# A change to a kernel

A Trainium2 kernel in Tile for eight cores. Each change is traced through the code before it is run; then its result is given, and at the end why.

## The inputs

From the reference program:

~~~python
D_MODEL = 1024
BATCH = 1
SEQ = 256
DEPTH = 2
MIX_WIDTH = D_MODEL
DN_HEAD_DIM = 128
DN_WIDTH = D_MODEL // 2
DN_HEADS = DN_WIDTH // DN_HEAD_DIM
SB_HEAD_DIM = 64
SB_WIDTH = MIX_WIDTH - DN_WIDTH
SB_HEADS = SB_WIDTH // SB_HEAD_DIM
CONV_K = 4
CHUNK = 64
SB_BLOCK = 128
D_FF = 2816
N_EXPERTS = 8
TOP_K = 2
D_FF_EXPERT = 3584
N_DENSE = (DEPTH + 1) // 2
N_MOE = DEPTH // 2
EPS = 1e-6
IN_SPLITS = (DN_WIDTH, DN_WIDTH, DN_WIDTH, DN_WIDTH, DN_HEADS, DN_HEADS, SB_WIDTH, SB_WIDTH, SB_WIDTH)
P_IN = sum(IN_SPLITS)
kernel_name = "hybrid_deltanet_stickbreaking_moe"
_drawn_inputs = setup_float32
def setup_float32(seed: int = 0) -> dict:
    key = jax.random.key(0)
    ks = jax.random.split(key, 19)
    def normal(k, shape, scale):
        return jax.random.normal(k, shape, jnp.float32) * scale
    def gain(k, shape):
        return 1.0 + 0.05 * jax.random.normal(k, shape, jnp.float32)
    x = normal(ks[0], (BATCH, SEQ, D_MODEL), 1.0)
    norm_mix_pre = gain(ks[1], (DEPTH, D_MODEL))
    norm_mix_post = gain(ks[2], (DEPTH, D_MODEL))
    norm_ffn_pre = gain(ks[3], (DEPTH, D_MODEL))
    norm_ffn_post = gain(ks[4], (DEPTH, D_MODEL))
    w_in = normal(ks[5], (DEPTH, D_MODEL, P_IN), D_MODEL ** -0.5)
    conv_w = normal(ks[6], (DEPTH, CONV_K, 3 * DN_WIDTH), CONV_K ** -0.5)
    dn_a_log = jnp.log(jax.random.uniform(ks[7], (DEPTH, DN_HEADS), jnp.float32, 1.0, 16.0))
    dt = jnp.exp(jax.random.uniform(ks[8], (DEPTH, DN_HEADS), jnp.float32, math.log(1e-3), math.log(1e-1)))
    dn_dt_bias = dt + jnp.log(-jnp.expm1(-dt))
    dn_norm_w = gain(ks[9], (DEPTH, DN_HEAD_DIM))
    sb_norm_w = gain(ks[10], (DEPTH, SB_HEAD_DIM))
    w_out = normal(ks[11], (DEPTH, MIX_WIDTH, D_MODEL), MIX_WIDTH ** -0.5)
    ffn_w_gate = normal(ks[12], (N_DENSE, D_MODEL, D_FF), D_MODEL ** -0.5)
    ffn_w_up = normal(ks[13], (N_DENSE, D_MODEL, D_FF), D_MODEL ** -0.5)
    ffn_w_down = normal(ks[14], (N_DENSE, D_FF, D_MODEL), D_FF ** -0.5)
    router_w = normal(ks[15], (N_MOE, D_MODEL, N_EXPERTS), D_MODEL ** -0.5)
    moe_w_gate = normal(ks[16], (N_MOE, N_EXPERTS, D_MODEL, D_FF_EXPERT), D_MODEL ** -0.5)
    moe_w_up = normal(ks[17], (N_MOE, N_EXPERTS, D_MODEL, D_FF_EXPERT), D_MODEL ** -0.5)
    moe_w_down = normal(ks[18], (N_MOE, N_EXPERTS, D_FF_EXPERT, D_MODEL), D_FF_EXPERT ** -0.5)
    return {"x": x, "norm_mix_pre": norm_mix_pre, "norm_mix_post": norm_mix_post,
            "norm_ffn_pre": norm_ffn_pre, "norm_ffn_post": norm_ffn_post, "w_in": w_in,
            "conv_w": conv_w, "dn_a_log": dn_a_log, "dn_dt_bias": dn_dt_bias, "dn_norm_w": dn_norm_w,
            "sb_norm_w": sb_norm_w, "w_out": w_out, "ffn_w_gate": ffn_w_gate, "ffn_w_up": ffn_w_up,
            "ffn_w_down": ffn_w_down, "router_w": router_w, "moe_w_gate": moe_w_gate,
            "moe_w_up": moe_w_up, "moe_w_down": moe_w_down}
def setup_float32(seed=0):
    import zlib
    import numpy as np
    out = dict(_drawn_inputs(seed))
    spreads = {}
    factors = {}
    for name, (base, spread) in spreads.items():
        noise = np.random.default_rng([zlib.crc32(name.encode()), seed]).standard_normal(out[name].shape)
        drawn = base * np.exp(spread * noise) if base else spread * noise
        out[name] = __import__('jax').numpy.asarray(drawn.astype(out[name].dtype))
    for name, factor in factors.items():
        out[name] = (out[name] * factor).astype(out[name].dtype)
    return out
def setup_inputs():
    return {k: jnp.asarray(v).astype(jnp.bfloat16) for k, v in setup_float32(0).items()}
~~~

## The kernel

This version passes the check below. Parts that the changes do not touch are left out, as marked.

~~~python
import math
from concourse import mybir
import concourse.bass as bass
from concourse.kernels.custom_comms.mesh import tile_mesh_einops_device
A = mybir.AluOpType
F = mybir.ActivationFunctionType
BF = mybir.dt.bfloat16
HF = mybir.dt.float16
FP = mybir.dt.float32
I32 = mybir.dt.int32
SYNC = mybir.DependencyInfo(mybir.DependencyClass.Sync, mybir.DependencyReason.DATA)
MESH = ("core_a", "core_b", "hbm")
GROUPS = [list(range(8))]
T = 256
D = 1024
NEG = -30000.0
EPS = 1e-6
FF = 3584
HSCALE = 1.0 / 16.0
def input_shard_spec():
    return {
        "ffn_w_gate": (None, None, MESH),
        "ffn_w_up": (None, None, MESH),
        "ffn_w_down": (None, MESH, None),
        "moe_w_gate": (None, MESH, None, None),
        "moe_w_up": (None, MESH, None, None),
        "moe_w_down": (None, MESH, None, None),
    }
class Kernel:
    def __init__(self, tc, ins, outs):
        self.tc, self.nc, self.ins, self.out = tc, tc.nc, ins, outs[0]
        self.uid = 0
    def nm(self, base):
        self.uid += 1
        return f"{base}_{self.uid}"
    TAGS = {
# ... lines 37 to 40 left out
    def sb(self, tag, shape, dt, pool=None):
        return (pool or self.mix).tile(shape, dt, name=self.nm(tag), tag=self.TAGS.get(tag, tag) if pool is None else tag)
    def ps(self, shape=(128, 512), dt=FP):
        return self.psum.tile(list(shape), dt, name=self.nm("ps"), tag="ps")
    def mm(self, out, lhsT, rhs, start, stop):
        return self.nc.tensor.matmul(out, lhsT, rhs, start=start, stop=stop)
    def warm(self, n, rhs):
        k, cols = rhs.partition_size(), rhs.free_size()
        for _ in range(n):
            self.mm(self.scr[:, 0:cols], self.ident16[0:k], rhs, True, True)
    def act(self, out, in_, func, **kw):
        return self.nc.scalar.activation(out=out, in_=in_, func=func, **kw)
    def tt(self, out, a, b, op, eng=None):
        return (eng or self.nc.vector).tensor_tensor(out=out, in0=a, in1=b, op=op)
    def ts(self, out, a, s1, s2, op0, op1=None, eng=None):
        kw = dict(out=out, in0=a, scalar1=s1, scalar2=s2, op0=op0)
        if op1 is not None:
            kw["op1"] = op1
        return (eng or self.nc.vector).tensor_scalar(**kw)
    def stt(self, out, a, s, b, op0, op1):
        return self.nc.vector.scalar_tensor_tensor(out=out, in0=a, scalar=s, in1=b, op0=op0, op1=op1)
    def cp(self, out, in_, eng=None):
        return (eng or self.nc.vector).tensor_copy(out=out, in_=in_)
    def a2a(self, out, in_):
        tile_mesh_einops_device(self.tc, out, in_, rearrange="R p S f -> S p R f", replica_groups=GROUPS)
    def ag(self, out, in_):
        tile_mesh_einops_device(self.tc, out, in_, repeat="R p f -> S p R f", replica_groups=GROUPS)
    def queue_moe(self):
        wg, wu, wd = (self.ins[k][0, 0] for k in ("moe_w_gate", "moe_w_up", "moe_w_down"))
        q = []
        half = FF // 2
        for h in range(2):
            for k in range(8):
                for dst, src in ((self.mg, wg), (self.mu, wu)):
                    t = dst[k][h]
                    if t is not None:
                        q.append((lambda t=t: t[:], src[k * 128:(k + 1) * 128, h * half:(h + 1) * half]))
        self.pref = q
        self.md = []
    def put_up(self, ap):
        k = self.late_up.pop(0)
        self.mu[k][1] = ap
        self.pref.append((lambda: ap, self.ins["moe_w_up"][0, 0][k * 128:(k + 1) * 128, FF // 2:]))
    def put_down(self, ap):
        k = len(self.md)
        self.md.append(ap)
        self.pref.append((lambda: ap, self.ins["moe_w_down"][0, 0][k * 128:(k + 1) * 128, :]))
    def slots(self, tags, ups, downs):
        half = FF // 2
        ts = [self.big.tile([128, half * ups + 1024 * downs], BF, name=self.nm("slot"), tag=t) for t in tags]
        for t in ts:
            for i in range(ups):
                self.put_up(t[:, half * i:half * i + half])
        for t in ts:
            for i in range(downs):
                self.put_down(t[:, half * ups + 1024 * i:half * ups + 1024 * i + 1024])
    def queue_late(self, pool):
        for i in range(len(self.late_up)):
            self.put_up(pool.tile([128, FF // 2], BF, name=f"mul{i}")[:])
        self.slots(("wout",), 0, 8)
        for i in range(28 - len(self.md)):
            self.put_down(pool.tile([128, 1024], BF, name=f"md{i}")[:])
    def prefetch(self, n, anchor=None):
        for _ in range(min(n, len(self.pref))):
            dst, src = self.pref.pop(0)
            i = self.nc.sync.dma_start(out=dst(), in_=src)
            if anchor is not None:
                self.tc.add_manual_dep(i.ins, anchor.ins.name, SYNC, reason="prefetch pacing")
    def load_win(self, l):
        nc, big = self.nc, self.big
        w = big.tile([128, 8, 578], BF, name=f"win{l}", tag="win")
        src = self.ins["w_in"][l].rearrange("(k p) n -> p k n", p=128)
# ... lines 113 to 125 left out
    def load_wout(self, l, anchor=None):
        w = self.big.tile([128, 8, 1024], BF, name=f"wout{l}", tag="wout")
        src = self.ins["w_out"][l]
        for o in (0, 64):
            d = self.nc.sync.dma_start(out=w[o:o + 64], in_=src[8 * o:8 * o + 512, :].rearrange("(r p) n -> p r n", p=64))
            if anchor is not None:
                self.tc.add_manual_dep(d.ins, anchor.ins.name, SYNC, reason="prefetch pacing")
        return w
    def constants(self):
        nc, c = self.nc, self.const
        g = nc.gpsimd
        def t(name, n, dt):
            return c.tile([128, n], dt, name=name, tag=name)
        self.ones = t("ones", 128, BF)
# ... lines 140 to 146 left out
        def sel(out, in_, cmp, fill, step=1, base=0, cm=-1, pat=None):
            g.affine_select(out=out, in_=in_, pattern=pat or [[step, 128]], compare_op=cmp, fill=fill, base=base,
                            channel_multiplier=cm)
        self.identf = t("identf", 128, FP)
        sel(self.identf[:], onef[:], A.is_equal, 0.0)
        self.ident = t("ident", 128, BF)
        g.tensor_copy(out=self.ident[:], in_=self.identf[:])
        self.ident16 = t("ident16", 128, HF)
# ... lines 155 to 187 left out
    def params(self):
        nc, ins = self.nc, self.ins
        prn = self.const.tile([64, 128], BF, name="prn", tag="prn")
# ... lines 191 to 193 left out
        ad = self.const.tile([128, 2, 8], BF, name="ad", tag="ad")
# ... lines 195 to 197 left out
        self.prm = self.const.tile([128, 96], FP, name="prmT", tag="prmT")
        pt = self.ps((128, 1024), BF)
        nc.tensor.transpose(pt[:, 0:64], prn[:], self.ident[0:64, 0:64])
        self.cp(self.prm[:, 0:64], pt[:, 0:64])
    def params2(self):
        nc, ins = self.nc, self.ins
        prm = self.const.tile([128, 128], BF, name="prm", tag="prm")
        nc.gpsimd.memset(prm[:], 0.0)
        s = nc.sync
        p, h = self.pid_s, self.pid_s // 2
        cw = ins["conv_w"].rearrange("l j n -> (l j) n")
# ... lines 209 to 215 left out
    def params3(self, prm):
        nc = self.nc
        pt = self.ps((128, 1024), BF)
        nc.tensor.transpose(pt[:, 0:32], prm[0:32, :], self.ident[0:32, 0:32])
        self.cp(self.prm[:, 64:96], pt[:, 0:32])
        self.ad = self.const.tile([128, 2, 2], FP, name="adc", tag="adc")
        hg = self.pid_g // 2
        for l in range(2):
            nc.gpsimd.tensor_copy(out=self.ad[:, :, l:l + 1], in_=self.ad8[:, :, bass.ds(hg + 4 * l, 1)])
        self.negA = self.const.tile([128, 2], FP, name="negA", tag="negA")
        self.act(self.negA[:], self.ad[:, 0, :], F.Exp)
        self.ts(self.negA[:], self.negA[:], -1.0, None, A.mult)
        self.diag = [self.make_diag(0, None)]
    def make_diag(self, l, eng):
        dq = self.const.tile([128, 4, 128], BF, name=f"dq{l}", tag=f"dq{l}")
        dk = self.const.tile([128, 4, 128], BF, name=f"dk{l}", tag=f"dk{l}")
        dv = self.const.tile([64, 4, 64], BF, name=f"dv{l}", tag=f"dv{l}")
        r = 4 * l
        for t, n, o in ((dk, 128, 72), (dq, 128, 64), (dv, 64, 80)):
            for j in range(4):
                self.ts(t[:, j, :], self.ident[0:n, 0:n], self.prm[0:n, o + r + j:o + r + j + 1], None, A.mult, eng=eng)
        return dq, dk, dv
    def rsqrt(self, out, in_, scale=1.0, post=None):
        t = self.sb("rsq%d" % in_.free_size(), [128, in_.free_size()], FP)
        n = in_.partition_size()
        self.act(t[0:n], in_, F.Ln, bias=self.eps[0:n, 0:1], scale=scale)
        return self.act(out, t[0:n], F.Exp, scale=-0.5)
    def colnorm(self, y):
        sq = self.sb("nsq", [128, 8, 32], BF)
        self.act(sq[:], y, F.Square)
        p = self.ps()
        for c in range(8):
            self.mm(p[:, 0:32], self.ones[:], sq[:, c, :], c == 0, c == 7)
        if self.scr is not None:
            self.warm(5, sq[:].rearrange("p c t -> p (c t)"))
        r = self.sb("nr", [128, 32], FP)
        self.rsqrt(r[:], p[:, 0:32], scale=1.0 / D)
        return r
    def wvec(self, row):
        return self.prm[:, row:row + 8].unsqueeze(2).to_broadcast([128, 8, 32])
    def residual(self, y, l, row):
        r = self.colnorm(y)
        yw = self.sb("yw", [128, 8, 32], FP)
        self.tt(yw[:], y, self.wvec(row + 8 * l), A.mult)
        self.tt(yw[:], yw[:], r[:].unsqueeze(1).to_broadcast([128, 8, 32]), A.mult)
        self.tt(self.x[:], self.x[:], yw[:], A.add)
    def prenorm(self, l, row, pool=None):
        r = self.colnorm(self.x[:])
        xw = self.sb("xw", [128, 8, 32], FP)
        self.tt(xw[:], self.x[:], self.wvec(row + 8 * l), A.mult)
        h = self.sb("hs", [128, 8, 32], HF, pool)
        self.tt(h[:], xw[:], r[:].unsqueeze(1).to_broadcast([128, 8, 32]), A.mult)
        return h
    def residual_prenorm(self, *a):
        with self.tc.manual_schedule(engines={mybir.EngineType.DVE}):
            return self.residual_prenorm_body(*a)
    def residual_prenorm_body(self, y, l, row, l2, row2, pool=None):
        b3 = [128, 8, 32]
        def colsum(p, src):
            for c in range(8):
                self.mm(p, self.ones[:], src[:, c, :], c == 0, c == 7)
        sy = self.sb("nsq", b3, BF)
        self.act(sy[:], y, F.Square)
        p = self.ps()
        pA, pB, pC = self.ps(), self.ps(), self.ps()
        sx = self.sb("nsx", b3, BF)
        self.act(sx[:], self.x[:], F.Square)
        yw = self.sb("yw", b3, FP)
        self.tt(yw[:], y, self.wvec(row + 8 * l), A.mult)
        colsum(p[:, 0:32], sy)
        colsum(pA[:, 0:32], sx)
        sw = self.sb("nsw", b3, BF)
        self.act(sw[:], yw[:], F.Square)
        xy = self.sb("nxy", b3, BF)
        self.stt(xy[:], yw[:], 2.0, self.x[:], A.mult, A.mult)
        colsum(pC[:, 0:32], sw)
        colsum(pB[:, 0:32], xy)
        self.warm(3, sw[:].rearrange("p c t -> p (c t)"))
        xw2 = self.sb("xw2", b3, FP)
        self.tt(xw2[:], self.x[:], self.wvec(row2 + 8 * l2), A.mult)
        yw2 = self.sb("yw2", b3, FP)
        self.tt(yw2[:], yw[:], self.wvec(row2 + 8 * l2), A.mult)
        r = self.sb("nr", [128, 32], FP)
        self.rsqrt(r[:], p[:, 0:32], scale=1.0 / D)
        t = self.sb("nt", [128, 32], FP)
        rb = r[:].unsqueeze(1).to_broadcast(b3)
        self.tt(t[:], r[:], pC[:, 0:32], A.mult)
        self.tt(t[:], t[:], pB[:, 0:32], A.add)
        self.tt(t[:], t[:], r[:], A.mult)
        self.tt(t[:], t[:], pA[:, 0:32], A.add)
        self.ts(t[:], t[:], 0.0, None, A.max)
        self.tt(yw2[:], yw2[:], rb, A.mult)
        self.tt(xw2[:], xw2[:], yw2[:], A.add)
        r2 = self.sb("nr2", [128, 32], FP)
        self.rsqrt(r2[:], t[:], scale=1.0 / D)
        h = self.sb("hs", b3, HF, pool)
        self.tt(h[:], xw2[:], r2[:].unsqueeze(1).to_broadcast(b3), A.mult)
        yr = self.sb("yr", b3, FP)
        self.tt(yr[:], yw[:], rb, A.mult, eng=self.nc.gpsimd)
        self.tt(self.x[:], self.x[:], yr[:], A.add, eng=self.nc.gpsimd)
        return h
    def gather_h(self, h):
        hr = self.sb("hr", [128, 8, 8, 32], HF)
        self.warm(10, h[:].rearrange("p c t -> p (c t)"))
        self.ag(hr[:].rearrange("p r c t -> p r (c t)"), h[:].rearrange("p c t -> p (c t)"))
        return (lambda c: hr[:, :, c, :]), hr
    def relayout(self, hr, pool=None):
        hc = self.sb("hc", [128, 8, 8, 32], HF, pool)
        v = hr[:].rearrange("p r c t -> p c r t")
        self.cp(hc[:, 0:5], v[:, 0:5])
        self.act(hc[:, 5:8], v[:, 5:8], F.Copy)
        return hc[:].rearrange("p c r t -> p c (r t)")
    def mixer(self, *a):
        E = mybir.EngineType
        with self.tc.manual_schedule(engines={E.PE, E.DVE}):
            return self.mixer_body(*a)
    def mixer_body(self, l, w, hmov, hstat, loads):
        nc, mm = self.nc, self.mm
        V, S, G = nc.vector, nc.scalar, nc.gpsimd
        dq, dk, dv = self.diag[l]
        def bc2(m):
            return m[:].unsqueeze(1).to_broadcast([128, 2, 128])
        def v2(ap):
            return ap.rearrange("p (b n) -> p b n", b=2)
        def tok(ap):
            return ap.rearrange("p (s t) -> p s t", s=8)
        def proj(out, off):
            for c in range(8):
                last = mm(out, w[:, c, off:off + 128], hmov(c), c == 0, c == 7)
            return last
        send = self.sb("send", [128, 8, 2, 32], FP)
        G.memset(send[64:128, :, 1, :], 0.0)
# ... lines 348 to 350 left out
        G.memset(cv[:, 0:4], 0.0)
        def sig(n, tag, shape):
            e = self.sb(tag, shape, FP)
            def step(i, src=None):
                if i == 0:
                    self.act(e[:], src, F.Exp, scale=-1.0)
                elif i == 1:
                    self.act(e[:], e[:], F.Ln, bias=1.0)
                else:
                    return self.act(e[:], e[:], F.Exp, scale=-1.0)
            return e, step
# ... lines 362 to 465 left out
        P = self.sb("P1", [128, 2, 128], HF)
        self.tt(P[:], Nd[:], bc2(self.ident16), A.add, eng=G)
        pvz = self.scrpool.tile([128, 512], FP, name=self.nm("pvz"), tag="scr")
# ... lines 469 to 491 left out
        def level(n, parts, evac):
            out = self.sb(f"lv{n}", [128, 2, parts[0]], HF)
            for b in range(2):
                p = self.ps()
                parts[1](b, p)
                evac[b](out[:, b], p[:, 0:parts[0]])
            return out
        def lv1(b, p):
            mm(p[:, 0:128], Md[:, b], Nd[:, b], True, True)
            mm(p[:, 128:256], Nd[:, b], Md[:, b], True, True)
# ... lines 502 to 510 left out
        R = self.sb("R", [128, 2, 192], HF)
# ... lines 512 to 521 left out
        def lv2(b, p):
            N2, M2 = L1[:, b, 0:128], L1[:, b, 128:256]
            mm(p[:, 0:128], M2, N2, True, True)
            mm(p[:, 128:256], N2, M2, True, True)
            mm(p[:, 256:384], M2, P[:, b], True, False)
            mm(p[:, 256:384], self.ident16[:], P[:, b], False, True)
# ... lines 528 to 543 left out
        def lv3(b, p):
            N4, M4, P2 = L2[:, b, 0:128], L2[:, b, 128:256], L2[:, b, 256:384]
            mm(p[:, 0:128], N4, M4, True, True)
            mm(p[:, 128:256], M4, P2, True, False)
            mm(p[:, 128:256], self.ident16[:], P2, False, True)
# ... lines 549 to 578 left out
        def lv4(b, p):
            M8, P3 = L3[:, b, 0:128], L3[:, b, 128:256]
            mm(p[:, 0:128], M8, P3, True, False)
            mm(p[:, 0:128], self.ident16[:], P3, False, True)
        X = level(4, (128, lv4), evs)
        mm(psq[:, 0:256], self.ones[:], sqq[:], True, True)
        W = self.sb("W", [128, 384], HF)
        self.act(W[:], pr[:, 0:384], F.Exp, scale=-1.0)
        def lv5(b, p):
            mm(p[:, 0:128], Mo[:, b], X[:, b], True, True)
            mm(p[:, 128:256], X[:, b], Mo[:, b], True, True)
            mm(p[:, 256:448], X[:, b], R[:, b], True, True)
# ... lines 591 to 600 left out
        pb = self.ps()
        mm(pb[64:128, 0:256], svn[:, 0, :], W[:, 0:256], True, False)
        mm(pb[64:128, 128:256], svn[:, 1, :], W[:, 256:384], False, True)
        def lv6(b, p):
            EN, EM, R1 = L5[:, b, 0:128], L5[:, b, 128:256], L5[:, b, 256:448]
            mm(p[:, 0:128], EM, EN, True, True)
            mm(p[:, 128:320], EN, R1, True, False)
            mm(p[:, 128:320], self.ident16[:], R1, False, True)
        L6 = level(6, (320, lv6), evs)
        self.stt(zw[:], pvz[64:128, 0:256], self.prm[64:128, 90 + l:91 + l], ez[:], A.mult, A.mult)
        pA = self.ps()
# ... lines 612 to 635 left out
        def out(n):
            b, hh = n // 2, n % 2
            r = slice(64 * hh, 64 * hh + 64)
            o = po[0:64, 64 * hh:64 * hh + 64]
            q = slice(0, 64 + 64 * hh)
            mm(o, vn[q, b, :], aT[q, b, 64 * hh:64 * hh + 64], True, n == 0)
            if n:
                mm(o, S16s[n - 1][:], qd[:, 64 * n:64 * n + 64], False, True)
        def tk(ap):
            return ap.rearrange("p (s t) -> p s t", s=4)
        def finish(b):
            sl = slice(128 * b, 128 * b + 128)
            self.act(osq[0:64, sl], po[0:64, 0:128], F.Square)
            self.tt(send[0:64, 4 * b:4 * b + 4, 0, :], tk(po[0:64, 0:128]), tk(zw[:, sl]), A.mult)
            pos = self.ps()
            mm(pos[0:64, 0:128], self.ones[0:64, 0:64], osq[0:64, sl], True, True)
            self.act(send[0:64, 4 * b:4 * b + 4, 1, :], tk(pos[0:64, 0:128]), F.Copy)
        for n in range(4):
# ... lines 654 to 665 left out
            if n < 3:
# ... lines 667 to 672 left out
                if n == 0:
                    self.cp(S16[:], pS[:, 0:64])
                    self.cp(Sn[:], pS[:, 0:64])
                else:
                    gl = eB[:, 64 * n + 63:64 * n + 64]
                    self.stt(S16[:], S32[:], gl, pS[:, 0:64], A.mult, A.add)
                    if n < 2:
                        self.stt(Sn[:], S32[:], gl, pS[:, 0:64], A.mult, A.add)
                S32 = Sn
                S16s.append(S16)
            if n < 2:
                sl = slice(128 * n, 128 * n + 128)
                self.stt(aT[:, n], pA[:, sl], sc[:, 2, n:n + 1], Di[:, sl], A.mult, A.mult)
            if n == 0:
                self.act(osq[64:128], pb[64:128, 0:256], F.Square)
                mm(pb[64:128, 256:512], self.ones[64:128, 0:64], osq[64:128], True, True)
                rb = self.sb("rb", [128, 256], FP)
                t = self.sb("rbt", [128, 256], FP)
                self.act(t[64:128], pb[64:128, 256:512], F.Ln, bias=self.eps[64:128, 0:1], scale=1.0 / 64)
                self.act(rb[64:128], t[64:128], F.Exp, scale=-0.5)
            if n == 1:
                finish(0)
                self.stt(send[64:128, :, 0, :], tok(pb[64:128, 0:256]), self.prm[64:128, 88 + l:89 + l], tok(rb[64:128]), A.mult, A.mult)
            if n == 3:
                out(3)
                finish(1)
        self.scr = self.scrpool.tile([128, 512], FP, name=self.nm("scr"), tag="scr")
        self.warm(9, osq[:])
        return send
    def outproj(self, l, send, w):
        recv = self.sb("recv", [128, 8, 2, 32], FP)
        self.a2a(recv[:].rearrange("p r a t -> p r (a t)"), send[:].rearrange("p s a t -> p s (a t)"))
        ss = self.sb("oss", [64, 4, 32], FP)
        r5 = recv[0:64].rearrange("p (j e) a t -> p j e a t", e=2)
        self.anchor = self.tt(ss[:], r5[:, :, 0, 1, :], r5[:, :, 1, 1, :], A.add)
        rs = self.sb("ors", [64, 4, 32], FP)
        lt = self.sb("olt", [64, 128], FP)
        self.act(lt[:], ss[:].rearrange("p j t -> p (j t)"), F.Ln, bias=self.eps[0:64, 0:1], scale=1.0 / 128)
        self.act(rs[:].rearrange("p j t -> p (j t)"), lt[:], F.Exp, scale=-0.5)
        pm = self.sb("pm", [128, 8, 32], HF)
        self.act(pm[64:128], recv[64:128, :, 0, :], F.Copy)
        p5 = pm[0:64].rearrange("p (j e) t -> p j e t", e=2)
        for e in range(2):
            self.tt(p5[:, :, e, :], r5[:, :, e, 0, :], rs[:], A.mult)
        py = self.ps()
        for c in range(8):
            for r in range(8):
                self.mm(py[:, 32 * c:32 * c + 32], w[:, r, 128 * c:128 * c + 128], pm[:, r, :], r == 0, r == 7)
        return py[:, 0:256].rearrange("p (c t) -> p c t", c=8)
    def ffn(self, wg, wu, wd, hmov, started):
        nc = self.nc
        nc.scalar.preload_act_table_set("silu_and_others")
        hid = self.sb("hid", [128, 3, 256], HF)
        for j in range(3):
            n = 128 if j < 2 else 96
            p = self.ps()
            for i, w in ((0, wg), (1, wu)):
                for c in range(8):
                    last = self.mm(p[0:n, 256 * i:256 * i + 256], w[:, c, 128 * j:128 * j + n], hmov(c), c == 0, c == 7)
                    if started is not None:
                        started(last)
                        started = None
            sg = self.sb("sg", [128, 256], FP)
            self.act(sg[0:n], p[0:n, 0:256], F.Silu)
            self.stt(hid[0:n, j, :], p[0:n, 256:512], HSCALE, sg[0:n], A.mult, A.mult)
        nc.scalar.preload_act_table_set("natural_log_exp_and_others")
        part = self.sb("part", [128, 8, 8, 32], HF)
        for c in range(8):
            p = self.ps()
            for j in range(3):
                n = 128 if j < 2 else 96
                self.mm(p[:, 0:256], wd[0:n, j, 128 * c:128 * c + 128], hid[0:n, j, :], j == 0, j == 2)
            i_ = p[:, 0:256].rearrange("p (s t) -> p s t", s=8)
            if c % 2:
                self.act(part[:, :, c, :], i_, F.Copy)
            else:
                self.cp(part[:, :, c, :], i_)
        return part
    def reduce_scatter(self, part, rr, scale, pool=None):
        self.a2a(rr, part)
        if self.scr is not None:
            self.warm(10, part[:, 7, :])
        p = self.ps()
        ident = self.ident16 if scale == 1.0 else self.id16s
        for r in range(8):
            last = self.mm(p[:, 0:256], ident[:], rr[:, r], r == 0, r == 7)
        self.anchor = last
        return p[:, 0:256].rearrange("p (c t) -> p c t", c=8)
    def moe(self, *a):
        E = mybir.EngineType
        with self.tc.manual_schedule(engines={E.PE, E.DVE}):
            return self.moe_body(*a)
    def moe_body(self, h, pool, psum):
        nc, tc, mm = self.nc, self.tc, self.mm
        V, S, G = nc.vector, nc.scalar, nc.gpsimd
        def sb(tag, shape, dt):
            return self.sb(tag, shape, dt, pool)
        self.queue_late(pool)
        t14 = pool.tile([128, 7168], BF, name="t14a", tag="t14")
        hr = t14[:, 0:2048].bitcast(HF).rearrange("p (r c t) -> p r c t", r=8, c=8)
        self.ag(t14[:, 0:2048].bitcast(HF).rearrange("p (r f) -> p r f", r=8), h[:].rearrange("p c t -> p (c t)"))
        gu = [psum.tile([128, 2, 256], FP, name=f"gu{i}") for i in range(3)]
        yp = [psum.tile([128, 2, 256], FP, name=f"yp{i}") for i in range(4)]
        misc = psum.tile([128, 512], FP, name="misc")
        for t in gu[0:2]:
            V.memset(t[:], 0.0)
        V.memset(gu[2][:], 0.0)
        self.scr = yp[3][:].rearrange("p a n -> p (a n)")
        self.warm(12, h[:].rearrange("p c t -> p (c t)"))
        lg = misc[:, 0:18].rearrange("p (b e) -> p b e", b=2)
        hc = t14[:, 2048:4096].bitcast(HF).rearrange("p (c r t) -> p c r t", c=8, r=8)
        v = hr.rearrange("p r c t -> p c r t")
        self.prefetch(100, self.cp(hc[:, 0:5], v[:, 0:5]))
        self.act(hc[:, 5:8], v[:, 5:8], F.Copy)
        hc = t14[:, 2048:4096].bitcast(HF).rearrange("p (c t) -> p c t", c=8)
        def hs(c, b):
            return hc[:, c, 128 * b:128 * b + 128]
# ... lines 790 to 792 left out
        ls = sb("ls", [128, 2, 9], FP)
        self.cp(ls[:], lg)
        m8 = sb("m8", [128, 2, 8], FP)
        for b in range(2):
# ... lines 797 to 799 left out
        self.tt(selh[:], own, m8[:, :, 1], A.is_ge)
        def half(t, dt):
            return t[:].rearrange("p a n -> p (a n)").bitcast(dt)
        ptr = [half(yp[i], HF) for i in range(3)]
        hn = t14[:, 4096:6144].bitcast(HF).rearrange("p (b d) -> p b d", b=2)
        for c in range(8):
            nc.tensor.transpose(ptr[0][:, 128 * c:128 * c + 128], hs(c, 0), self.ident16[:])
        mm(misc[:, 32:33], self.stri[:], selh[:, 0:1], True, True)
        mm(misc[:, 33:34], self.stri[:], selh[:, 1:2], True, False)
        mm(misc[:, 33:34], self.ones[:], selh[:, 0:1], False, True)
        mm(misc[:, 34:35], self.ones[:], selh[:, 0:1], True, False)
        mm(misc[:, 34:35], self.ones[:], selh[:, 1:2], False, True)
        for c in range(8):
            nc.tensor.transpose(ptr[1 + c // 4][:, 128 * (c % 4):128 * (c % 4) + 128], hs(c, 1), self.ident16[:])
        d = sb("rd", [128, 2, 2], FP)
        sel = sb("sel", [128, 2], FP)
# ... lines 816 to 856 left out
        n = nc.tensor.value_load(cnt[0:1, 0:1], min_val=1, max_val=256)
        nc.tensor.move_shape([reg], [[(1, n)]])
        def dyn(ap):
            return ap.shape_from_register(reg)
        t14 = pool.tile([128, 7168], BF, name="t14b", tag="t14")
        hid = t14[:].rearrange("p (f n) -> p f n", f=28)
        PT = sb("PT", [128, 2, 256], BF)
        for f in range(28):
            t = gu[f % 3]
            h, o = f // 14, (f % 14) * 128
            for i, ws in ((0, self.mg), (1, self.mu)):
                for k in range(8):
                    mm(dyn(t[:, i, :]), ws[k][h][:, o:o + 128], dyn(xg[:, k, :]), k == 0, k == 7)
            sg = pool.tile([128, 256], BF, name=f"msg{f}", tag=f"msg{f % 3}")
            self.act(sg[:], t[:, 0, :], F.Silu)
            self.tt(hid[:, f, :], t[:, 1, :], sg[:], A.mult)
            if f == 4:
                mb = misc[:].bitcast(BF)
                for q in range(2):
                    for b in range(2):
                        nc.tensor.transpose(mb[:, 256 * q + 128 * b:256 * q + 128 * b + 128], Pg[:, b, 128 * q:128 * q + 128], self.ident[:])
                self.cp(PT[:], mb[:, 0:512].rearrange("p (q n) -> p q n", q=2))
        S.preload_act_table_set("natural_log_exp_and_others")
        bank = [yp[i] for i in (0, 2, 3, 1)]
        acc = [bank[c // 2][:, c % 2, :] for c in range(7)] + [gu[1][:, 0, :]]
        def down(c, f):
            mm(dyn(acc[c]), self.md[f][:, 128 * c:128 * c + 128], dyn(hid[:, f, :]), f == 0 and (c % 2 == 0 or c == 7),
               f == 27 and (c % 2 == 1 or c == 6))
        fo = 18
        for f in range(fo):
            for c in range(8):
                down(c, f)
        self.mw_close()
        fin = self.open_fin()
        xnat = self.xnat = self.sb("xn32", [32, 1024], FP, fin)
        for i in range(2):
            pb = misc if i else gu[2][:].rearrange("p a n -> p (a n)")
            for c in range(4):
                nc.tensor.transpose(pb[0:32, 128 * c:128 * c + 128], self.x[:, 4 * i + c, :], self.identf[:])
            self.cp(xnat[:, 512 * i:512 * i + 512], pb[0:32])
        yT = self.sb("xg", [128, 8, 256], BF, pool)
        t4 = self.sb("mtail", [128, 6144], BF, fin)
        yn = t4[:, 0:2048].rearrange("p (q d) -> p q d", q=2)
        part = t4[:, 2048:4096].bitcast(HF).rearrange("p (s c t) -> p s c t", s=8, c=8)
        ev = [lambda o, i: self.act(o, i, F.Copy), self.cp]
        def D(cs, e):
            for f in range(fo, 28):
                for c in cs:
                    down(c, f)
            if len(cs) == 2:
                ev[e](yT[:, cs[0]:cs[0] + 2, :], bank[cs[0] // 2][:])
            else:
                ev[e](yT[:, cs[0], :], acc[cs[0]])
        def TR(cs, t, e):
            pb = half(t, BF)
            m = len(cs)
            for i, c in enumerate(cs):
                for q in range(2):
                    nc.tensor.transpose(pb[:, 128 * (m * q + i):128 * (m * q + i) + 128], yT[:, c, 128 * q:128 * q + 128], self.ident[:])
            ev[e](yn[:, :, 128 * cs[0]:128 * cs[0] + 128 * m], pb[:, 0:256 * m].rearrange("p (q d) -> p q d", q=2))
        def SC(cs, o, e):
            for i, c in enumerate(cs):
                for q in range(2):
                    mm(o[:, 256 * i:256 * i + 256], yn[:, q, 128 * c:128 * c + 128], PT[:, q, :], q == 0, q == 1)
            m = len(cs)
            ev[e](part[:, :, cs[0]:cs[0] + m, :], o[:, 0:256 * m].rearrange("p (c s t) -> p s c t", c=m, s=8))
        D((0, 1), 0)
        D((2, 3), 1)
        TR((0, 1), gu[0], 1)
        D((4, 5), 0)
        TR((2, 3), gu[2], 0)
        SC((0, 1), misc[:], 1)
        D((6,), 0)
        D((7,), 1)
        TR((4, 5), gu[0], 1)
        SC((2, 3), half(yp[0], FP), 0)
        TR((6,), gu[2], 0)
        TR((7,), yp[2], 1)
        SC((4, 5), misc[:], 0)
        SC((6,), half(yp[0], FP), 1)
        SC((7,), half(yp[3], FP), 0)
        self.scr = yp[1][:].rearrange("p a n -> p (a n)")
        return t4[:, 2048:4096].bitcast(HF).rearrange("p (s f) -> p s f", s=8), t4[:, 4096:6144].bitcast(HF).rearrange("p (r f) -> p r f", r=8), fin
    def run(self):
        tc, nc, ins = self.tc, self.nc, self.ins
        self.pid_s = nc.sync.partition_id()
        self.pid_g = nc.gpsimd.partition_id()
        self.late_up = list(range(8))
        with tc.manual_schedule(engines={mybir.EngineType.Activation}), tc.tile_pool(name="const", bufs=1) as self.const:
            mw_cm = tc.tile_pool(name="mw", bufs=1, side="right")
            mw = mw_cm.__enter__()
            def wt(n, k, h):
                if n == "mu" and h == 1 and k in self.late_up:
                    return None
                return mw.tile([128, FF // 2], BF, name=f"{n}{k}_{h}")
            self.mg = [[wt("mg", k, h) for h in range(2)] for k in range(8)]
            self.mu = [[wt("mu", k, h) for h in range(2)] for k in range(8)]
            big_cm = tc.tile_pool(name="big", bufs=1)
            self.big = big_cm.__enter__()
            with (
                tc.tile_pool(name="mix", bufs=1) as self.mix,
                tc.tile_pool(name="scr", bufs=1, space=bass.MemoryType.PSUM) as self.scrpool,
                tc.tile_pool(name="ps", bufs=7, space=bass.MemoryType.PSUM) as self.psum,
            ):
                h = self.front()
            with (
                tc.tile_pool(name="moe", bufs=1, reuse_waits="tile") as pool,
                tc.tile_pool(name="ps2", bufs=1, space=bass.MemoryType.PSUM, reuse_waits="tile") as ps2,
            ):
                self.mw_close = lambda: mw_cm.__exit__(None, None, None)
                fin_cm = tc.tile_pool(name="fin", bufs=1, side="right", reuse_waits="tile")
                self.open_fin = fin_cm.__enter__
                part, rr, fin = self.moe(h, pool, ps2)
                self.tail(part, rr, fin, ps2)
                fin_cm.__exit__(None, None, None)
            big_cm.__exit__(None, None, None)
    def front(self):
        tc, nc, ins = self.tc, self.nc, self.ins
        xn = self.sb("xn", [128, 2, 1024], BF)
# ... lines 976 to 1009 left out
        rwt = self.const.tile([128, 8, 9], BF, name="rw", tag="rw")
        rsrc = ins["router_w"][0].rearrange("(k p) e -> p k e", p=128)
        nc.sync.dma_start(out=rwt[:, :, 0:8], in_=rsrc)
        nc.gpsimd.tensor_copy(out=rwt[:, :, 8:9], in_=rwt[:, :, bass.ds(self.pid_g, 1)])
        self.rw = rwt
        w_out = self.load_wout(0)
        wg = self.big.tile([128, 8, 352], BF, name="fwg", tag="fwg")
        wu = self.big.tile([128, 8, 352], BF, name="fwu", tag="fwu")
        wd = self.big.tile([128, 3, 1024], BF, name="fwd", tag="fwd")
        nc.sync.dma_start(out=wg[:], in_=ins["ffn_w_gate"][0].rearrange("(k p) n -> p k n", p=128))
        nc.sync.dma_start(out=wu[:], in_=ins["ffn_w_up"][0].rearrange("(k p) n -> p k n", p=128))
        nc.sync.dma_start(out=wd[:, 0:2, :], in_=ins["ffn_w_down"][0, 0:256, :].rearrange("(k p) n -> p k n", p=128))
        nc.sync.dma_start(out=wd[0:96, 2, :], in_=ins["ffn_w_down"][0, 256:352, :])
        self.queue_moe()
        px = self.ps((128, 1024), BF)
        for c in range(8):
            nc.tensor.transpose(px[:, 32 * c:32 * c + 32], xo[:, 128 * c:128 * c + 128], self.ident[0:32, 0:32])
        self.x = self.sb("xT", [128, 8, 32], FP, self.const)
        self.cp(self.x[:], px[:, 0:256].rearrange("p (c t) -> p c t", c=8))
        send = self.mixer(0, w_in, lambda c: hT[:, c, :], lambda c, b: hT[:, c, 128 * b:128 * b + 128], (5, 0, 0, 0))
        w_in = self.load_win(1)
        self.diag.append(self.make_diag(1, nc.gpsimd))
        y = self.outproj(0, send, w_out)
        self.prefetch(4, self.anchor)
        h = self.residual_prenorm(y, 0, 16, 0, 32)
        hmov, _ = self.gather_h(h)
        def started(inst):
            self.w_out1 = self.load_wout(1, inst)
            self.prefetch(2, inst)
        part = self.ffn(wg, wu, wd, hmov, started)
        w_out = self.w_out1
        self.slots(("fwg", "fwu"), 1, 1)
        self.slots(("fwd",), 0, 3)
        rr = self.sb("rr", [128, 8, 256], HF)
        y = self.reduce_scatter(part[:].rearrange("p s c t -> p s (c t)"), rr[:], 1.0 / HSCALE)
        self.prefetch(2, self.anchor)
        h = self.residual_prenorm(y, 0, 48, 1, 0)
        hmov, hr = self.gather_h(h)
        hc = self.relayout(hr)
        hstat = lambda c, b: hc[:, c, 128 * b:128 * b + 128]
        send = self.mixer(1, w_in, hmov, hstat, (-13, 0, 0, 0))
        self.slots(("win",), 2, 1)
        y = self.outproj(1, send, w_out)
        self.prefetch(7, self.anchor)
        h = self.residual_prenorm(y, 1, 16, 1, 32, self.const)
        onef = self.const.tile([128, 128], FP, name="onef2", tag="onef2")
        nc.vector.memset(onef[:], 1.0)
        self.stri = self.const.tile([128, 128], BF, name="stri", tag="stri")
        nc.gpsimd.affine_select(out=self.stri[:], in_=onef[:], pattern=[[1, 128]], compare_op=A.is_gt, fill=0.0, base=0,
                                channel_multiplier=-1)
        self.iota = self.const.tile([128, 256], FP, name="iota", tag="iota")
        nc.gpsimd.iota(self.iota[:], pattern=[[1, 256]], base=0, channel_multiplier=0, allow_small_or_imprecise_dtypes=True)
        return h
    def tail(self, *a):
        E = mybir.EngineType
        with self.tc.manual_schedule(engines={E.PE, E.DVE}):
            self.tail_body(*a)
    def tail_body(self, part, rr, pool, ps2):
        nc = self.nc
        sb0 = self.sb
        self.sb = lambda tag, shape, dt, p=None: sb0(tag, shape, dt, p or pool)
        banks = iter(("gu0", "gu1", "gu2"))
        self.ps = lambda shape=(128, 512), dt=FP: ps2.tile(list(shape), dt, name=self.nm("psf"), tag=next(banks))
        y = self.reduce_scatter(part, rr, 1.0)
        sq = self.sb("tsq", [128, 8, 32], BF)
        self.act(sq[:], y, F.Square)
        yw = self.sb("tyw", [128, 8, 32], HF)
        self.tt(yw[:], y, self.wvec(56), A.mult)
        p = self.ps()
        pt = self.ps((32, 1024), HF)
        for c in range(8):
            self.mm(p[0:32, 0:1], sq[:, c, :], self.ones[:, 0:1], c == 0, c == 7)
        for c in range(8):
            nc.tensor.transpose(pt[:, 128 * c:128 * c + 128], yw[:, c, :], self.ident16[:])
        r = self.sb("tr", [32, 1], FP)
        self.rsqrt(r[:], p[0:32, 0:1], scale=1.0 / D)
        xn = self.sb("xnat", [32, 1024], BF)
        self.stt(xn[:], pt[:], r[:, 0:1], self.xnat[:], A.mult, A.add)
        xa = pool.tile([128, 8192], BF, name="xall", tag="xall")[0:32].rearrange("p (r d) -> p r d", r=8)
        self.ag(xa, xn[:])
        nc.sync.dma_start(out=self.out[0].rearrange("(r t) d -> t r d", t=32), in_=xa)
def kernel(tc, ins, outs):
    Kernel(tc, ins, outs).run()
~~~

## The check

Each version is built for the chip and then run in the instruction-level simulator with its race detector on. The run must end, and the outputs must be finite and agree with the reference within bounds. A version can fail by a data race, a semaphore race, a deadlock, NaN or inf, wrong values, a read of memory that it has not written, or a refusal by the build. The simulator fills memory that was never written with NaN and refuses most reads of bytes that still belong to an earlier tile. Tile gives a tile its slot at its first write; tiles of one tag take their slots in the order in which the code first writes them, while other ready work may be reordered; a deadlock over slots is found when the kernel is built.

## Change 1, to the kernel above

~~~diff
--- before.py
+++ after.py
@@ -227,9 +227,9 @@
         self.ts(self.negA[:], self.negA[:], -1.0, None, A.mult)
         self.diag = [self.make_diag(0, None)]
     def make_diag(self, l, eng):
-        dq = self.const.tile([128, 4, 128], BF, name=f"dq{l}", tag=f"dq{l}")
-        dk = self.const.tile([128, 4, 128], BF, name=f"dk{l}", tag=f"dk{l}")
-        dv = self.const.tile([64, 4, 64], BF, name=f"dv{l}", tag=f"dv{l}")
+        dq = self.mix.tile([128, 4, 128], BF, name=f"dq{l}", tag="dq")
+        dk = self.mix.tile([128, 4, 128], BF, name=f"dk{l}", tag="dk")
+        dv = self.mix.tile([64, 4, 64], BF, name=f"dv{l}", tag="dv")
         r = 4 * l
         for t, n, o in ((dk, 128, 72), (dq, 128, 64), (dv, 64, 80)):
             for j in range(4):
@@ -271,52 +271,47 @@
             return self.residual_prenorm_body(*a)
     def residual_prenorm_body(self, y, l, row, l2, row2, pool=None):
         b3 = [128, 8, 32]
-        def colsum(p, src):
-            for c in range(8):
-                self.mm(p, self.ones[:], src[:, c, :], c == 0, c == 7)
+        x, G = self.x, self.nc.gpsimd
+        p, pB, pC = self.ps(), self.ps(), self.ps()
+        pA = self.pA
         sy = self.sb("nsq", b3, BF)
-        self.act(sy[:], y, F.Square)
-        p = self.ps()
-        pA, pB, pC = self.ps(), self.ps(), self.ps()
-        sx = self.sb("nsx", b3, BF)
-        self.act(sx[:], self.x[:], F.Square)
         yw = self.sb("yw", b3, FP)
-        self.tt(yw[:], y, self.wvec(row + 8 * l), A.mult)
-        colsum(p[:, 0:32], sy)
-        colsum(pA[:, 0:32], sx)
+        self.square_mul(y, sy, yw, self.wvec(row + 8 * l))
+        self.colsum(p[:, 0:32], sy)
         sw = self.sb("nsw", b3, BF)
         self.act(sw[:], yw[:], F.Square)
         xy = self.sb("nxy", b3, BF)
-        self.stt(xy[:], yw[:], 2.0, self.x[:], A.mult, A.mult)
-        colsum(pC[:, 0:32], sw)
-        colsum(pB[:, 0:32], xy)
-        self.warm(3, sw[:].rearrange("p c t -> p (c t)"))
+        self.stt(xy[:], yw[:], 2.0, x[:], A.mult, A.mult)
+        self.colsum(pC[:, 0:32], sw)
+        self.colsum(pB[:, 0:32], xy)
+        self.warm_src = sw[:].rearrange("p c t -> p (c t)")
+        self.warm(3, self.warm_src)
         xw2 = self.sb("xw2", b3, FP)
-        self.tt(xw2[:], self.x[:], self.wvec(row2 + 8 * l2), A.mult)
+        self.tt(xw2[:], x[:], self.wvec(row2 + 8 * l2), A.mult, eng=G)
         yw2 = self.sb("yw2", b3, FP)
         self.tt(yw2[:], yw[:], self.wvec(row2 + 8 * l2), A.mult)
         r = self.sb("nr", [128, 32], FP)
         self.rsqrt(r[:], p[:, 0:32], scale=1.0 / D)
         t = self.sb("nt", [128, 32], FP)
         rb = r[:].unsqueeze(1).to_broadcast(b3)
+        self.tt(yw2[:], yw2[:], rb, A.mult, eng=G)
+        self.tt(xw2[:], xw2[:], yw2[:], A.add, eng=G)
         self.tt(t[:], r[:], pC[:, 0:32], A.mult)
         self.tt(t[:], t[:], pB[:, 0:32], A.add)
         self.tt(t[:], t[:], r[:], A.mult)
         self.tt(t[:], t[:], pA[:, 0:32], A.add)
         self.ts(t[:], t[:], 0.0, None, A.max)
-        self.tt(yw2[:], yw2[:], rb, A.mult)
-        self.tt(xw2[:], xw2[:], yw2[:], A.add)
         r2 = self.sb("nr2", [128, 32], FP)
         self.rsqrt(r2[:], t[:], scale=1.0 / D)
         h = self.sb("hs", b3, HF, pool)
         self.tt(h[:], xw2[:], r2[:].unsqueeze(1).to_broadcast(b3), A.mult)
         yr = self.sb("yr", b3, FP)
-        self.tt(yr[:], yw[:], rb, A.mult, eng=self.nc.gpsimd)
-        self.tt(self.x[:], self.x[:], yr[:], A.add, eng=self.nc.gpsimd)
+        self.tt(yr[:], yw[:], rb, A.mult)
+        self.tt(x[:], x[:], yr[:], A.add)
         return h
     def gather_h(self, h):
         hr = self.sb("hr", [128, 8, 8, 32], HF)
-        self.warm(10, h[:].rearrange("p c t -> p (c t)"))
+        self.warm(17, self.warm_src)
         self.ag(hr[:].rearrange("p r c t -> p r (c t)"), h[:].rearrange("p c t -> p (c t)"))
         return (lambda c: hr[:, :, c, :]), hr
     def relayout(self, hr, pool=None):
@@ -701,6 +696,7 @@
         return send
     def outproj(self, l, send, w):
         recv = self.sb("recv", [128, 8, 2, 32], FP)
+        self.ssq_x()
         self.a2a(recv[:].rearrange("p r a t -> p r (a t)"), send[:].rearrange("p s a t -> p s (a t)"))
         ss = self.sb("oss", [64, 4, 32], FP)
         r5 = recv[0:64].rearrange("p (j e) a t -> p j e a t", e=2)
@@ -714,11 +710,11 @@
         p5 = pm[0:64].rearrange("p (j e) t -> p j e t", e=2)
         for e in range(2):
             self.tt(p5[:, :, e, :], r5[:, :, e, 0, :], rs[:], A.mult)
-        py = self.ps()
+        py = [self.ps() for _ in range(2)]
         for c in range(8):
             for r in range(8):
-                self.mm(py[:, 32 * c:32 * c + 32], w[:, r, 128 * c:128 * c + 128], pm[:, r, :], r == 0, r == 7)
-        return py[:, 0:256].rearrange("p (c t) -> p c t", c=8)
+                self.mm(py[c // 4][:, 32 * (c % 4):32 * (c % 4) + 32], w[:, r, 128 * c:128 * c + 128], pm[:, r, :], r == 0, r == 7)
+        return self.halves(py)
     def ffn(self, wg, wu, wd, hmov, started):
         nc = self.nc
         nc.scalar.preload_act_table_set("silu_and_others")
@@ -751,13 +747,34 @@
     def reduce_scatter(self, part, rr, scale, pool=None):
         self.a2a(rr, part)
         if self.scr is not None:
-            self.warm(10, part[:, 7, :])
-        p = self.ps()
+            self.warm(15, part[:, 7, :])
+        p = [self.ps() for _ in range(2)]
         ident = self.ident16 if scale == 1.0 else self.id16s
-        for r in range(8):
-            last = self.mm(p[:, 0:256], ident[:], rr[:, r], r == 0, r == 7)
+        v = rr if len(rr.shape) == 3 else None
+        for i in range(2):
+            for r in range(8):
+                last = self.mm(p[i][:, 0:128], ident[:], v[:, r, 128 * i:128 * i + 128], r == 0, r == 7)
         self.anchor = last
-        return p[:, 0:256].rearrange("p (c t) -> p c t", c=8)
+        return self.halves(p)
+    def halves(self, p):
+        return [t[:, 0:128].rearrange("p (c t) -> p c t", c=4) for t in p]
+    def square_mul(self, y, sq, yw, w):
+        def a(i):
+            self.act(sq[:, 4 * i:4 * i + 4], y[i], F.Square)
+        def v(i):
+            self.tt(yw[:, 4 * i:4 * i + 4], y[i], w[:, 4 * i:4 * i + 4], A.mult)
+        a(0)
+        v(1)
+        a(1)
+        v(0)
+    def colsum(self, p, src):
+        for c in range(8):
+            self.mm(p, self.ones[:], src[:, c, :], c == 0, c == 7)
+    def ssq_x(self):
+        sx = self.sb("nsx", [128, 8, 32], BF)
+        self.act(sx[:], self.x[:], F.Square)
+        self.pA = self.ps()
+        self.colsum(self.pA[:, 0:32], sx)
     def moe(self, *a):
         E = mybir.EngineType
         with self.tc.manual_schedule(engines={E.PE, E.DVE}):
@@ -777,8 +794,13 @@
         for t in gu[0:2]:
             V.memset(t[:], 0.0)
         V.memset(gu[2][:], 0.0)
+        xnat = self.xnat = sb("xn32", [64, 512], FP)
+        pb = yp[0][0:64].rearrange("p a n -> p (a n)")
+        for c in range(8):
+            nc.tensor.transpose(pb[32 * (c // 4):32 * (c // 4) + 32, 128 * (c % 4):128 * (c % 4) + 128], self.x[:, c, :], self.identf[:])
+        self.cp(xnat[:], pb)
         self.scr = yp[3][:].rearrange("p a n -> p (a n)")
-        self.warm(12, h[:].rearrange("p c t -> p (c t)"))
+        self.warm(7, h[:].rearrange("p c t -> p (c t)"))
         lg = misc[:, 0:18].rearrange("p (b e) -> p b e", b=2)
         hc = t14[:, 2048:4096].bitcast(HF).rearrange("p (c r t) -> p c r t", c=8, r=8)
         v = hr.rearrange("p r c t -> p c r t")
@@ -888,12 +910,6 @@
                 down(c, f)
         self.mw_close()
         fin = self.open_fin()
-        xnat = self.xnat = self.sb("xn32", [32, 1024], FP, fin)
-        for i in range(2):
-            pb = misc if i else gu[2][:].rearrange("p a n -> p (a n)")
-            for c in range(4):
-                nc.tensor.transpose(pb[0:32, 128 * c:128 * c + 128], self.x[:, 4 * i + c, :], self.identf[:])
-            self.cp(xnat[:, 512 * i:512 * i + 512], pb[0:32])
         yT = self.sb("xg", [128, 8, 256], BF, pool)
         t4 = self.sb("mtail", [128, 6144], BF, fin)
         yn = t4[:, 0:2048].rearrange("p (q d) -> p q d", q=2)
@@ -926,15 +942,15 @@
         D((4, 5), 0)
         TR((2, 3), gu[2], 0)
         SC((0, 1), misc[:], 1)
-        D((6,), 0)
-        D((7,), 1)
-        TR((4, 5), gu[0], 1)
-        SC((2, 3), half(yp[0], FP), 0)
-        TR((6,), gu[2], 0)
+        D((6,), 1)
+        TR((4, 5), gu[0], 0)
+        SC((2, 3), half(yp[0], FP), 1)
+        D((7,), 0)
+        TR((6,), gu[2], 1)
+        SC((4, 5), misc[:], 0)
         TR((7,), yp[2], 1)
-        SC((4, 5), misc[:], 0)
-        SC((6,), half(yp[0], FP), 1)
-        SC((7,), half(yp[3], FP), 0)
+        SC((6,), half(yp[0], FP), 0)
+        SC((7,), half(yp[3], FP), 1)
         self.scr = yp[1][:].rearrange("p a n -> p (a n)")
         return t4[:, 2048:4096].bitcast(HF).rearrange("p (s f) -> p s f", s=8), t4[:, 4096:6144].bitcast(HF).rearrange("p (r f) -> p r f", r=8), fin
     def run(self):
@@ -1041,6 +1057,7 @@
         self.slots(("fwg", "fwu"), 1, 1)
         self.slots(("fwd",), 0, 3)
         rr = self.sb("rr", [128, 8, 256], HF)
+        self.ssq_x()
         y = self.reduce_scatter(part[:].rearrange("p s c t -> p s (c t)"), rr[:], 1.0 / HSCALE)
         self.prefetch(2, self.anchor)
         h = self.residual_prenorm(y, 0, 48, 1, 0)
@@ -1068,25 +1085,27 @@
         nc = self.nc
         sb0 = self.sb
         self.sb = lambda tag, shape, dt, p=None: sb0(tag, shape, dt, p or pool)
-        banks = iter(("gu0", "gu1", "gu2"))
+        banks = iter(("gu0", "gu1", "gu2", "yp0"))
         self.ps = lambda shape=(128, 512), dt=FP: ps2.tile(list(shape), dt, name=self.nm("psf"), tag=next(banks))
         y = self.reduce_scatter(part, rr, 1.0)
         sq = self.sb("tsq", [128, 8, 32], BF)
-        self.act(sq[:], y, F.Square)
         yw = self.sb("tyw", [128, 8, 32], HF)
-        self.tt(yw[:], y, self.wvec(56), A.mult)
+        self.square_mul(y, sq, yw, self.wvec(56))
         p = self.ps()
-        pt = self.ps((32, 1024), HF)
+        pt = self.ps((64, 512), HF)
+        for g in range(2):
+            for c in range(8):
+                self.mm(p[32 * g:32 * g + 32, 0:1], sq[:, c, :], self.ones[:, 0:1], c == 0, c == 7)
         for c in range(8):
-            self.mm(p[0:32, 0:1], sq[:, c, :], self.ones[:, 0:1], c == 0, c == 7)
-        for c in range(8):
-            nc.tensor.transpose(pt[:, 128 * c:128 * c + 128], yw[:, c, :], self.ident16[:])
-        r = self.sb("tr", [32, 1], FP)
-        self.rsqrt(r[:], p[0:32, 0:1], scale=1.0 / D)
-        xn = self.sb("xnat", [32, 1024], BF)
+            nc.tensor.transpose(pt[32 * (c // 4):32 * (c // 4) + 32, 128 * (c % 4):128 * (c % 4) + 128], yw[:, c, :], self.ident16[:])
+        r = self.sb("tr", [64, 1], FP)
+        self.rsqrt(r[:], p[0:64, 0:1], scale=1.0 / D)
+        xn = self.sb("xnat", [64, 512], BF)
         self.stt(xn[:], pt[:], r[:, 0:1], self.xnat[:], A.mult, A.add)
-        xa = pool.tile([128, 8192], BF, name="xall", tag="xall")[0:32].rearrange("p (r d) -> p r d", r=8)
+        xa = pool.tile([128, 4096], BF, name="xall", tag="xall")[0:64].rearrange("p (r d) -> p r d", r=8)
         self.ag(xa, xn[:])
-        nc.sync.dma_start(out=self.out[0].rearrange("(r t) d -> t r d", t=32), in_=xa)
+        o = self.out[0].rearrange("(r t) (g d) -> g t r d", t=32, g=2)
+        nc.sync.dma_start(out=o[0], in_=xa[0:32])
+        nc.scalar.dma_start(out=o[1], in_=xa[32:64])
 def kernel(tc, ins, outs):
     Kernel(tc, ins, outs).run()
~~~

### Trace

1. The hunks in order.
- `make_diag`: dq/dk/dv move from `const` (a tag per layer) to `mix` tags "dq", "dk", "dv".
- `residual_prenorm_body`: `y` becomes a list of two APs, pA comes from `self.pA`, xw2/yw2 work moves to GpSimd, and yr and the x update move to DVE.
- `gather_h`: 17 warm matmuls on `self.warm_src`.
- `outproj`: `ssq_x` added, py in two banks.
- `reduce_scatter`: two banks. New helpers `halves`, `square_mul`, `colsum`, `ssq_x`.
- `moe_body`: xnat is built early through yp0 as [64, 512]; the late build is removed; D/TR/SC are reordered.
- `front`: `ssq_x` before `reduce_scatter`.
- `tail_body`: four banks, 64-partition layout, two output DMAs.

2. Diagonals. Is dq1 written over dq0 while mixer 0 reads it? `self.diag.append(self.make_diag(1, nc.gpsimd))` follows `mixer(0, ...)`, so all traced readers of dq0 precede the first write of dq1, and the release of the single slot waits for them. Nothing in mixer 0 depends on dq1, so no cycle forms. Per partition, `const` loses 2 × (1024+1024+512) = 5120 bytes and `mix` gains 2560. Whether omitted mixer lines use these tags cannot be seen.

3. `ssq_x` and the "ps" tag (7 slots). Who writes `self.pA` before `residual_prenorm_body` reads it? There are three calls: two follow `outproj`, which runs `ssq_x`, and one follows the explicit `self.ssq_x()` in `front`. The first sees the x transposed from the input, the other two the x left by the preceding residual. First-write order is pA, py0, py1, p, pC, pB: six live banks at most, within seven. `p, pB, pC` are created in another order than written, but a slot comes at the first write. The table `TAGS` is left out, so sharing of "nsx" stays unseen.

4. `outproj` matmuls. For c=0 the output is `py[0][:, 0:32]`, for c=3 columns 96:128, for c=4 `py[1][:, 0:32]`, for c=7 columns 96:128. Each group runs r=0..7 before the next starts, so a start flag clearing the bank's written bits (the Trainium skill, PSUM page) meets only finished groups. `halves` reads columns 0:128 of each, all written, as [128, 4, 32].

5. `square_mul`. Can ACT and DVE meet in one bank? Trace order is a(0) bank 0 on ACT, v(1) bank 1 on DVE, a(1) bank 1, v(0) bank 0. Tile orders v(1) before a(1) and a(0) before v(0). ACT holds a(0), a(1); DVE holds v(1), v(0). The cross waits point forward only, so neither a collision nor a cycle arises. The slice `w[:, 4 * i:4 * i + 4]` gives [128, 4, 32], matching.

6. The residual on GpSimd. Operands of the three moved operations are x, prm, yw2, xw2 and r, all SBUF, so the engine's lack of PSUM access does not bite. The pA, pB, pC reads remain on DVE, one PSUM input each. Is x overwritten before GpSimd has read it for xw2? `self.tt(x[:], x[:], yr[:], A.add)` is a later write of x, and Tile places the WAR wait. h waits for GpSimd's xw2; GpSimd's inputs were produced by earlier DVE and ACT work.

7. Warm source. `self.warm_src` is set before `self.warm(3, ...)`, hence before `gather_h`. It keeps sw alive past h. Could sw's longer life block something the 17 matmuls need? They need only sw, ident16 and the scratch bank, none of which comes from h. They write 256 columns of a 512-column bank.

8. `reduce_scatter`. Both callers pass three-dimensional rr ([128, 8, 256]), so `v` is never None. For i=1, columns 128:256 hold c=4..7, as `halves` names them. Groups i=0 and i=1 have separate banks, so reading the first while PE writes the second is safe.

9. Early xnat. Transposes write rows 0:32 for c=0..3 and rows 32:64 for c=4..7, columns 128·(c%4): c=0 gives [0:32, 0:128], c=5 gives [32:64, 128:256], c=7 gives [32:64, 384:512]. All 64 × 512 fp32 words are written, exactly one bank. Start partition 32 is a legal column tile by the TensorE page of the Trainium skill, with M=32. fp32 output matches fp32 input. Is x final here? The last update is in `residual_prenorm(y, 1, 16, 1, 32, ...)`, before `moe`. Is `identf` available? It is a `const` tile already used for this. DVE's `self.cp(xnat[:], pb)` waits on PE transposes that need nothing later on DVE.

10. yp0 afterwards. `ptr[0]` overwrites it with 8 × 128 fp16, the full 2048 bytes, and waits for the copy. Columns beyond the dynamic count in the down accumulators therefore hold the same finite values as previously. Warm into yp3 drops from 12 to 7 repeats over the same 256 columns. xnat adds 2048 bytes to the moe pool against 5120 freed in `const`; fin loses 4096 and 8192.

11. Reordered tail of moe.
- gu0 is reused by TR45 after the TR01 evacuation, gu2 by TR6 after TR23's, misc by SC45 after SC01's, yp0 by SC23 after D01's, and again by SC6 after SC23's.
- yp2 is free after D23, yp3 after D45.
- ACT order is D01, D45, TR23, TR45, D7, SC45, SC6; DVE order is D23, TR01, SC01, D6, SC23, TR6, TR7, SC7.
- Each waits on PE work placed earlier in PE's order: TR45 precedes D7, and TR6 follows D6's DVE copy.
- Each SC has its yn columns from an earlier TR. Does removing the late xnat leave misc or gu2 unwritten? SC01 writes all 512 columns and TR23 all it evacuates, so nothing is missing.

12. Tail banks. The sequence is gu0, gu1 (reduce), gu2 (p), yp0 (pt): exactly four. Last uses are TR45 on gu0, D7 on gu1, TR6 on gu2, SC6 on yp0; scratch is yp1, disjoint. A 64 × 512 fp16 tile needs 1024 bytes of its bank.

13. Tail values. p rows 0:32 and 32:64 both receive the token sums, in different quadrants, so the second start flag does not clear the first's bits. pt row 32g+t, column 128·(c%4) holds channel block c=4g+c%4, matching xnat. pt is written in fp16 with even runs, matching the transposed input. `r` is [64, 1], `eps[0:64]` matches, and the final stt has one PSUM tensor, `pt`, and SBUF `xnat`, all 64 partitions from 0.

14. Output. `xa` is [64, 8, 512], the gather source [64, 512]. `o[0]` is [32, 8, 512] over columns 0:512 and `o[1]` over 512:1024, taken from `xa[32:64]`. The DRAM regions are disjoint and each DMA depends on the gather. One is issued from ACT, a legal queue, as that engine's last work.

15. Every suspicion closed on a printed line. The riskiest new access is the x transpose into rows 32:64 of yp0, closed by the loop filling the whole [64, 512] region before `self.cp(xnat[:], pb)` and by Tile's wait before `ptr[0]` reuses the bank. Residual doubt lies in the omitted `TAGS` and mixer lines. The forecast is a pass.

Verdict before the run: it passes the check (chance of passing: 83 in 100).

### Result

The version passed the check.

## Why change 1 passed

A near version was refused by the build:

~~~text
ValueError: Not enough space for pool "moe" with 66.875 kb per partition, max_allocated=0 in MemoryType.SB. There was 65.21875 kb per partition left
Pool allocated at kernel.py:1120
~~~

From that version to this one:

~~~diff
--- before.py
+++ after.py
@@ -228,7 +228,7 @@
         self.diag = [self.make_diag(0, None)]
     def make_diag(self, l, eng):
-        dq = self.const.tile([128, 4, 128], BF, name=f"dq{l}", tag=f"dq{l}")
-        dk = self.const.tile([128, 4, 128], BF, name=f"dk{l}", tag=f"dk{l}")
-        dv = self.const.tile([64, 4, 64], BF, name=f"dv{l}", tag=f"dv{l}")
+        dq = self.mix.tile([128, 4, 128], BF, name=f"dq{l}", tag="dq")
+        dk = self.mix.tile([128, 4, 128], BF, name=f"dk{l}", tag="dk")
+        dv = self.mix.tile([64, 4, 64], BF, name=f"dv{l}", tag="dv")
         r = 4 * l
         for t, n, o in ((dk, 128, 72), (dq, 128, 64), (dv, 64, 80)):
~~~

The pass could most easily have broken on SBUF space. The early `xnat = self.xnat = sb("xn32", [64, 512], FP)` puts 512 × 4 = 2048 bytes per partition into the pool "moe".

The near version differs only in `make_diag`, which keeps the diagonals in `self.const`. Its message asks 66.875 KiB for "moe" with 65.21875 KiB left, so it is 1.65625 KiB (1696 bytes) short. Taking out the 2 KiB of `xn32` gives 64.875 KiB, which would have fitted by 0.34375 KiB (computed, not run).

In the passing version two layers of dq, dk and dv, 2 × (1024 + 1024 + 512) = 5120 bytes, leave `const`, which stays open to the end. They go to `mix`, whose `with` block ends after `h = self.front()`, before "moe" opens. About 70.21875 KiB is then left, a margin of about 3.34 KiB (computed).

Sharing one slot per tag is sound because `self.diag.append(self.make_diag(1, nc.gpsimd))` comes after `mixer(0, ...)`, so layer 0's readers precede layer 1's first write.

The deciding rule, that a pool must fit in what the open pools leave, comes from the message; the lifetimes come from the code.

The trace in hindsight. The forecast was right. Steps 2 and 10 decided it: 5120 bytes freed in `const` against 2048 added to "moe", a net 3072 bytes. Neither step noted that `mix` closes before "moe" opens, nor that the old margin would have been only 0.34375 KiB, so the closest risk got half a sentence while step 15 named the yp0 transpose. Step 10's "fin loses 4096 and 8192" holds, and the bf16 `xnat` tile saves a further 1024. Steps 2 and 3 rested partly on left-out mixer lines and on `TAGS`; the passing run settles those doubts for the check, not for the chip.

To carry over. When a change adds a tile to a late pool, add its bytes against what the pools still open at that point hold, and check that a tile moved to free space lands in a pool that closes earlier and whose single slot is rewritten only after its last reader.
